# A change to a kernel

A Trainium2 kernel in raw Bass. Each change is traced through the code before it is run; then its result is given, and at the end why.

## The inputs

From the reference program:

~~~python
D_MODEL = 1024
BATCH = 1
SEQ = 512
DEPTH = 2
BLOCK = 128
EPS = 1e-6
HEAD_DIM = 64
SB_HEADS = 8
SW_HEADS = 8
SW_KV_HEADS = 2
SW_GROUP = SW_HEADS // SW_KV_HEADS
WINDOW = 128
SB_WIDTH = SB_HEADS * HEAD_DIM
SW_Q_WIDTH = SW_HEADS * HEAD_DIM
SW_KV_WIDTH = SW_KV_HEADS * HEAD_DIM
EVEN_SPLITS = [SB_WIDTH, SB_WIDTH, SB_WIDTH, SW_Q_WIDTH, SW_KV_WIDTH, SW_KV_WIDTH]
EVEN_IN_WIDTH = sum(EVEN_SPLITS)
EVEN_OUT_WIDTH = SB_WIDTH + SW_Q_WIDTH
REL_BUCKETS = 32
REL_MAX_DIST = 128
MLA_HEADS = 16
MLA_NOPE_DIM = 64
MLA_ROPE_DIM = 32
MLA_V_DIM = 64
MLA_Q_RANK = 384
MLA_KV_RANK = 256
MLA_DOWN_WIDTH = MLA_Q_RANK + MLA_KV_RANK + MLA_ROPE_DIM
ROPE_THETA = 10000.0
FFN_HIDDEN = -(-8 * D_MODEL // (3 * 256)) * 256
N_EVEN = (DEPTH + 1) // 2
N_ODD = DEPTH // 2
F32 = jnp.float32
DEPTH_2 = 1
MIX_DIM = D_MODEL
RWKV_HEADS = 8
RWKV_HEAD_DIM = 64
RWKV_DIM = RWKV_HEADS * RWKV_HEAD_DIM
LORA_W = 64
LORA_A = 64
LORA_G = 128
DIFF_HEADS = 4
DIFF_HEAD_DIM = 64
Q_BLOCK = 128
def setup_inputs(seed=0):
    out = dict(first_inputs(seed))
    for name, value in second_inputs(seed + 1).items():
        if name != "x":
            out[name + "_2"] = value
    return out
def setup_inputs(seed=0):
    import zlib
    import numpy as np
    out = dict(_drawn_inputs(seed))
    spreads = {}
    factors = {'even_sinks': 2.958,
     'mla_q_norm': 8.0,
     'mla_kv_norm': 7.014,
     'k_k_2': 8.0,
     'ln_x_b_2': 5.959,
     'lambda_q1_2': 4.301,
     'lambda_k1_2': 4.157,
     'lambda_q2_2': 5.789,
     'conv_b_2': 3.486}
    for name, (base, spread) in spreads.items():
        noise = np.random.default_rng([zlib.crc32(name.encode()), seed]).standard_normal(out[name].shape)
        drawn = base * np.exp(spread * noise) if base else spread * noise
        out[name] = __import__('jax').numpy.asarray(drawn.astype(out[name].dtype))
    for name, factor in factors.items():
        out[name] = (out[name] * factor).astype(out[name].dtype)
    return out
~~~

## The kernel

This version passes the check below. Parts that the changes do not touch are left out, as marked.

~~~python
from contextlib import ExitStack
import math
import numpy as np
import concourse.bass as bass
from concourse import mybir
F32 = mybir.dt.float32
F32R = mybir.dt.float32r
BF16 = mybir.dt.bfloat16
I32 = mybir.dt.int32
ACT = mybir.ActivationFunctionType
ALU = mybir.AluOpType
AX = mybir.AxisListType
P = 128
SEQ = 512
D = 1024
KT = D // P
ST = SEQ // P
# ... lines 18 to 30 left out
def constants():
    q = np.arange(P)[:, None]
    k = np.arange(P)[None, :]
    cols = []
# ... lines 35 to 130 left out
NORMS = [("even", 8), ("ffn0", 8), ("mla", 8), ("q", 3), ("kv", 2), ("ffn1", 8), ("pre", 8), ("post", 8), ("fpre", 8)]
# ... lines 132 to 137 left out
def build(nc, d, out, scratch, stages):
    units, first = units_of(stages, d)
    NU = len(units)
    norm_use, sq_base, split_base, n_sq, n_split = {}, {}, {}, 0, 0
# ... lines 142 to 155 left out
    with ExitStack() as ctx:
# ... lines 157 to 160 left out
        bank = [ctx.enter_context(nc.psum_tensor(f"bank{i}", [P, 512], F32)) for i in range(8)]
        nconst = d["const_cols"].shape[1]
        con = sb("con", [P, nconst])
# ... lines 164 to 172 left out
        XH = sb("XH", [P, KT, SEQ], F32R)
# ... lines 174 to 207 left out
        setup_loaded = sem("setup_loaded")
# ... lines 209 to 213 left out
        turned = sem("turned")
        turned_out = sem("turned_out")
# ... lines 216 to 225 left out
        sq_ready = sem("sq_ready")
# ... lines 227 to 230 left out
        rstd_ready = sem("rstd_ready")
# ... lines 232 to 235 left out
        norm_hi = sem("norm_hi")
# ... lines 237 to 239 left out
        normed_out = sem("normed_out")
        scaled_out = sem("scaled_out")
# ... lines 242 to 254 left out
        down_ready = sem("down_ready")
# ... lines 256 to 358 left out
        vrow = region(3 * P, 3, P)
# ... lines 360 to 395 left out
        gain_row = arena[:, fin_at:fin_at + D]
        fin = arena[:, fin_at + D:fin_at + D + ST * D].rearrange("p (a n) -> p a n", n=D)
# ... lines 398 to 453 left out
        S = region(512, 2, 4, CH)
# ... lines 455 to 482 left out
        frstd = small[:, 86:90]
# ... lines 484 to 545 left out
        down_base = {s: KT * i for i, s in enumerate(ffn_order)}
# ... lines 547 to 551 left out
            return {"even": (turned_out, 1 + p + 1), "ffn0": (lin_free, out_tiles("even") + p + 1),
                    "mla": (down_added, down_base["ffn0"] + p + 1), "ffn1": (lin_free, out_tiles("mla") + p + 1),
                    "pre": (down_added, down_base["ffn1"] + p + 1), "post": (lin_free, out_tiles("mix2") + p + 1),
                    "fpre": (normed_out, p + 1)}[name]
# ... lines 556 to 558 left out
        def gain_of(name, k):
            return gain12[:, k:k + 1] if name == "pre" else V(GAIN[name][0], GAIN[name][1] + k)
# ... lines 561 to 576 left out
        def units_read():
# ... lines 578 to 580 left out
            for u, (stage, _) in enumerate(units):
# ... lines 582 to 585 left out
                elif stage.endswith("_down") and ffn_name in hid_base:
# ... lines 587 to 589 left out
                    else:
                        read.append((down_ready, down_base[ffn_name] + KT))
# ... lines 592 to 604 left out
        def latent_pair(pp):
# ... lines 606 to 608 left out
            return XH[:, slot, :], XL[:, slot, :]
        LATENT_OUT = (4, 5, 6, 7, 3, 0, 1, 2)
        SCORE = (0, 1, 2, 7)
        def banded_keys(n):
            pair, i = divmod(n, 4)
            tiles = min(i + 1, 2)
            return pair, i, tiles, slice(P * (i + 1 - tiles), P * (i + 1))
# ... lines 616 to 622 left out
        def chunk(n):
            return slice(n * CH, (n + 1) * CH)
        def base_of(h):
            return 64 * (h % 2)
        def side(h):
            return slice(CH * h, CH * (h + 1))
        def quarter(q):
            return slice(BL * q, BL * (q + 1))
# ... lines 631 to 634 left out
        def feature_blocks(x):
            return x.rearrange("p (a b) -> p a b", b=P)
        def token_major(half, t):
            return X[:, 4 * half:4 * half + 4, P * t:P * (t + 1)]
# ... lines 639 to 647 left out
        WSCORE = (4, 5, 6, 2)
        SBOFF = {0: 0, 1: 512, 3: 896, 2: 1024}
        SBANK = {0: (0, 0), 1: (1, 0), 3: (1, 384), 2: (2, 0)}
        SBSET = ((4, 5, 6), (0, 1, 2))
        SBPIECE = (((1, 512, 512), (2, 1024, 256)), ((0, 0, 512),))
        SBOUT = (7, 3)
        KVB = (3, 7)
# ... lines 655 to 662 stand in the diff
                sp.dma_start(dst, src).then_inc(w_loaded[slot], 16)
            def load_plain(u):
                if u >= 2:
                    sp.wait_ge(w_lo_ready, u - 1)
                load(u % 2, units[u][1])
            def by_block(i):
                return inv[i].rearrange("(n q) (r j) -> q r n j", q=4, j=BL)
            def inverse_blocks():
                sp.wait_ge(rw_ak, 4)
                for q in range(4):
                    sp.dma_start(by_block(0)[q], Ak[quarter(q), :, quarter(q % 2)]).then_inc(inv_out, 16)
                sp.wait_ge(inv_out, 64)
                sp.dma_start(Asub.rearrange("p a b -> p (a b)"), inv[0]).then_inc(inv_in, 16)
                sp.wait_ge(inv_solved, 1)
                sp.dma_start(inv[1], XTs.rearrange("p a b -> p (a b)")).then_inc(inv_in, 16)
                sp.wait_ge(inv_solved, 2)
                sp.dma_start(inv[2], Xs.rearrange("p a b -> p (a b)")).then_inc(inv_out, 16)
                sp.wait_ge(inv_in, 32)
                sp.wait_ge(rw_zero, 1)
                for q in range(4):
                    sp.dma_start(XTbd[0][quarter(q), :, quarter(q)], by_block(1)[q][:, 0:16, :]).then_inc(inv_back, 16)
                sp.wait_ge(inv_out, 80)
                for q in range(4):
                    sp.dma_start(Xc[quarter(q), :, :], by_block(2)[q]).then_inc(inv_back, 16)
                sp.wait_ge(rw_zero, 2)
                for q in range(4):
                    sp.dma_start(XTbd[1][quarter(q), :, quarter(q)], by_block(1)[q][:, 16:32, :]).then_inc(inv_late, 16)
            def load_x(f):
                sp.dma_start(xtok[:, :, P * f:P * (f + 1)],
                             d["x"][0].rearrange("(a p) n -> p a n", p=P)[:, :, P * f:P * (f + 1)])\
                    .then_inc(x_loaded[min(f, KT - 2)], 16)
            def half_unit(half):
                rows = slice(KT // 2 * half, KT // 2 * (half + 1))
                return w_raw[:, 0, 1024 * half:1024 * (half + 1)].rearrange("p (t n) -> p t n", n=256), units[0][1][:, rows, :]
            load_x(0)
            sp.dma_start(*half_unit(0)).then_inc(w_first, 16)
            for f in range(1, 4):
                load_x(f)
            sp.dma_start(*half_unit(1)).then_inc(w_loaded[0], 16)
# ... lines 702 to 704 left out
            sp.dma_start(con[:, 2 * P:nconst], d["const_cols"][:, 2 * P:nconst]).then_inc(consts_loaded, 16)
            u = 2
            while u < NU:
                stage = units[u][0]
                if stage.endswith("_up"):
# ... lines 710 to 712 left out
                    with sp.Fori(1, HT // 2) as i:
                        for c, w in enumerate((gate, up)):
                            sp.wait_ge(w_lo_ready, i * 2 + (u + c - 1))
                            load((u + c) % 2, w[:, bass.ds(i * 256, 256)].rearrange("(t p) n -> p t n", p=P))
                    u += HT
                elif stage.startswith("ffn"):
# ... lines 719 to 721 left out
                    with sp.Fori(1, 5) as i:
                        for c in range(2):
                            sp.wait_ge(w_lo_ready, i * 2 + (u + c - 1))
# ... lines 725 to 728 left out
                else:
                    if u == first["mix_out"]:
                        inverse_blocks()
                        sp.wait_ge(rw_al, 2)
                    if u == first["mix_out"] + 1:
                        sp.wait_ge(rw_t, NCH)
                    load_plain(u)
                    u += 1
# ... lines 737 to 744 stand in the diff
                    sp.dma_start(out[0][rows, cols], fin[:, t, cols]).then_inc(stored, 16)
            sp.wait_ge(stored, 16 * 2 * ST)
        @block.gpsimd
        def _(pool):
            links = [0]
            def link(ins):
# ... lines 751 to 753 left out
            def sum_squares(name):
                for k in range(tiles_of[name] - (name == "post")):
                    j = sq_base[name] + k
                    pool.wait_ge(sq_ready, j + 1)
# ... lines 758 to 762 left out
                    else:
                        pool.wait_ge(sq_used, summed(j))
                        pool.tensor_tensor(sq_acc, sq_acc, squares[:, j % 3, :], ALU.add).then_inc(sq_used, 1)
            pool.dma_start(sinks, d["even_sinks"].broadcast_to([P, 8])).then_inc(side_loaded, 16)
            pool.dma_start(tabx[0:32, :], d["rel_bias_table"]).then_inc(side_loaded, 16)
            pool.wait_ge(turned, 9)
            pool.wait_ge(sq_used, ST)
            for parity in range(2):
                rows = slice(64 - 64 * parity, 128 - 64 * parity)
# ... lines 772 to 786 left out
            for s in stages:
# ... lines 788 to 790 left out
                if s in ("ffn0", "ffn1"):
                    sum_squares(s)
                    if s == "ffn1":
                        pool.dma_start(lamv[:, 0:256], d["lambdas"].broadcast_to([P, 256])).then_inc(side_loaded, 16)
                if s == "ffn2":
                    sum_squares("post")
                    at = vcol["ln_ffn_post_2"]
# ... lines 798 to 805 stand in the diff
                if s == "mla":
                    sum_squares("mla")
                    sum_squares("q")
                    sum_squares("kv")
                if s == "mix2":
                    sum_squares("pre")
                    pool.wait_ge(down_added, down_base["ffn1"] + KT)
# ... lines 813 to 816 left out
                    pool.wait_ge(rstd_ready, norm_use["pre"] + 1)
# ... lines 818 to 876 left out
                    inner_rows(0, 1)
                    pool.wait_ge(rw_al, 1)
                    inner_rows(1, NCH)
                    pool.wait_ge(rw_al, 2)
                    for c in range(1, NCH):
                        bonus(c)
                        value_rows(c)
# ... lines 884 to 889 stand in the diff
                act.wait_ge(act_link, links[0])
            def exp_and_log():
                act.preload_act_table_set("natural_log_exp_and_others")
            def split(u):
                if u >= NU:
                    return
                act.wait_ge(w_loaded[u % 2], 16 * (u // 2 + 1))
                if u >= 2:
                    act.wait_ge(*read_of[u - 2])
                for to, frm in split_pieces(u, w_raw, w_hi):
                    last = act.activation(to, frm, ACT.Copy)
                last.then_inc(w_hi_ready, 1)
            def square(j, src, scale):
                if j >= 3:
                    act.wait_ge(sq_used, summed(j - 2))
                act.activation(squares[:, j % 3, :], src, ACT.Square, scale=scale).then_inc(sq_ready, 1)
# ... lines 906 to 909 left out
            def high(name, p):
                k = tile_at(name, p)
                act.wait_ge(*x_ready(name, p))
                act.activation(XH[:, k, :], X[:, k, :], ACT.Copy, scale=gain_of(name, k)).then_inc(norm_hi, 1)
            def feed(name):
                for p in range(KT):
                    high(name, p)
# ... lines 917 to 921 left out
            def up_split():
# ... lines 923 to 925 left out
                act.activation(w_hi[:, u % 2, :], w_raw[:, u % 2, :], ACT.Copy).then_inc(w_hi_ready, 1)
            def turned_kept(k):
                act.wait_ge(turned, 10 + k + 1)
                act.activation(X[:, k, :], bank[TURN_BANK[k]][:, :], ACT.Copy).then_inc(turned_out, 1)
            def own_split(u):
# ... lines 931 to 933 left out
                act.activation(own_hi, w_raw[:, u % 2, :], ACT.Copy).then_inc(w_hi_ready, 1)
            def reciprocal_root(name, to=rstd, eps=epsb[:, 0:1]):
                act.wait_ge(ss_ready, norm_use[name] + 1)
                link(act.activation(to, bank[7][:, :], ACT.Ln, bias=eps))
                act.activation(to, to, ACT.Exp, scale=-0.5).then_inc(rstd_ready, 1)
            def attention(name, between=lambda n: None):
                A = ATT[name]
                groups, g0, h0 = A["list"], A["g0"], A["h0"]
                def evacuate(n):
# ... lines 943 to 948 left out
                    act.activation(PTb[:, g % 2, lo:hi], bank[3 + g % 2][:, lo:hi], ACT.Copy).then_inc(at_pt, 1)
                for n, (h, gi, tiles) in enumerate(groups):
# ... lines 951 to 957 left out
                    for i, k0, nk, c in tiles:
                        last = act.activation(Pb[:, g % 3, c:c + P * nk], src[:, c:c + P * nk], ACT.Exp,
                                              bias=negm[:, hh % 2, i:i + 1],
                                              scale=A["scale"],
# ... lines 962 to 967 left out
            def latent_attention(half):
                A = ATT[f"mla{half}"]
                groups, g0 = A["list"], A["g0"]
                def evacuate(n):
# ... lines 972 to 977 left out
                    act.activation(PTm[:, g % 4, lo:hi], bank[3 + g % 2][:, lo:hi], ACT.Copy).then_inc(at_pt, 1)
                def pair_high(p):
                    act.wait_ge(at_o, g0 + 6 * p + 6)
                    pp = 4 * half + p
                    act.activation(latent_pair(pp)[0], bank[5 + pp % 2][:, :], ACT.Copy).then_inc(ot_hi, 1)
# ... lines 983 to 1000 left out
            def banded_attention():
                def evacuate(n):
# ... lines 1003 to 1006 left out
                    act.activation(PTw[:, n % 4, 0:2 * P * tiles], bank[n % 2][:, 0:2 * P * tiles],
                                   ACT.Copy).then_inc(wn_pt, 1)
                for n in range(16):
# ... lines 1010 to 1013 left out
                    for k in range(2):
                        last = act.activation(Pw[:, n % 4, k, lo:257], Sw[:, n % 2, k, lo:257], ACT.Exp, scale=-1.0,
# ... lines 1016 to 1027 left out
            def even_out_high(m):
                t, at = EVEN_OUT[m]
                act.wait_ge(wn_o, 8 if m < 2 else 16)
                act.activation(XH[:, 4 + t, :], bank[at][:, :], ACT.Copy).then_inc(ot_hi, 1)
            def ln_part(h, piece):
# ... lines 1033 to 1039 left out
                link(act.activation(part, part, ACT.Exp, scale=-1.0))
# ... lines 1041 to 1056 left out
            def out_pair(t):
# ... lines 1058 to 1060 left out
                act.activation(XH[:, t, :], bank[SBOUT[t % 2]][:, :], ACT.Copy).then_inc(sb_ohi, 1)
# ... lines 1062 to 1066 left out
                            highs(name, 0, 5)
                        mean_square(name, 2 * (u - first[stage]) + t)
                    if u == tok_units(stage)[-1]:
                        highs(name, 5, KT)
            def highs(name, k0, k1):
                for k in range(k0, k1):
                    if k < KT - 1:
# ... lines 1074 to 1080 stand in the diff
                    high("even", k)
                act.wait_ge(w_loaded[0], 16)
                act.activation(w_hi[:, 0, 1024:2048], w_raw[:, 0, 1024:2048], ACT.Copy).then_inc(w_hi_ready, 1)
                for k in range(4, KT):
                    high("even", k)
                qkv = tok_units("even_qkv")
                split(qkv[0] + 1)
                for f in range(KT - 1):
                    act.wait_ge(x_loaded[f], 16 if f < KT - 2 else 32)
                for t in range(ST):
                    act.activation(xtok[:, t, :], xtok[:, t, :], ACT.Square,
                                   scale=1.0 / 32, accum_out=xsq[:, t:t + 1]).then_inc(sq_ready, 1)
                reciprocal_root("even")
# ... lines 1094 to 1107 left out
            def ffn_hidden_split(s, u0, j):
                for c in range(2):
                    k = 2 * j + c
                    to = XH[:, k % 4, :] if j else early_hi[:, c, :]
                    act.activation(to, hid[:, k, :], ACT.Copy).then_inc(hs_hi, 1)
            def ffn(s):
                u0, h0 = first[s + "_up"], hid_base[s]
                if s == "ffn2":
                    feed("fpre")
                def up_high(i, last=False):
# ... lines 1118 to 1122 left out
                    act.activation(w_hi[:, (u0 + 1) % 2, :], w_raw[:, (u0 + 1) % 2, :], ACT.Copy).then_inc(w_hi_ready, 1)
                def body(i):
                    for c in range(2):
                        act.wait_ge(g_out, i * 2 + (h0 + c + 1))
                        if s != "ffn2":
# ... lines 1128 to 1130 left out
                        else:
                            act.wait_ge(hid_done, i * 2 + h0)
                            act.activation(cv[:, c, :], raw_u[:, c, :], ACT.Identity, scale=V3(i, c, 2, 0),
                                           bias=VB(i, c, 0)).then_inc(cv_act, 1)
                    if s == "ffn2" and isinstance(i, int) and i == 0:
                        up_high(1)
                    else:
                        act.wait_ge(w_loaded[u0 % 2], i * 16 + 16 * (u0 // 2 + 2))
                        act.wait_ge(g_ready, i * 2 + (h0 + 2))
                        act.activation(w_hi[:, u0 % 2, :], w_raw[:, u0 % 2, :], ACT.Copy).then_inc(w_hi_ready, 1)
                    if s == "ffn2":
                        for c in range(2):
                            act.wait_ge(u_out, i * 2 + (h0 + c + 1))
                            act.activation(cv[:, 2 + c, :], raw_u[:, 2 + c, :], ACT.Identity, scale=V3(i, c, 2, 1),
# ... lines 1145 to 1169 left out
                with act.Fori(0, 4) as i:
                    for c in range(2):
# ... lines 1172 to 1174 left out
                        act.activation(w_hi[:, slot, :], w_raw[:, slot, :], ACT.Copy).then_inc(w_hi_ready, 1)
                        for e in range(2):
                            act.activation(XH[:, 2 * c + e:2 * c + e + 1, :],
                                           hid[:, bass.ds(i * 4 + (4 + 2 * c + e), 1), :], ACT.Copy).then_inc(hs_hi, 1)
# ... lines 1179 to 1188 left out
                if s == "ffn2":
                    for t in range(ST):
                        for n in range(2):
                            i = 2 * t + n
                            act.wait_ge(down_ready, down_base["ffn2"] + i + 1)
                            act.activation(junk[i], bank[i][:, :], ACT.Square, scale=1.0 / 32,
                                           accum_out=fsq[:, i:i + 1]).then_inc(sq_ready, 1)
                        act.wait_ge(out_mean, t + 1)
                        link(act.activation(frstd[:, t:t + 1], fmean[:, t:t + 1], ACT.Ln))
                        act.activation(frstd[:, t:t + 1], frstd[:, t:t + 1], ACT.Exp, scale=-0.5).then_inc(rstd_ready, 1)
            def mla():
# ... lines 1200 to 1212 left out
                for k in range(3):
                    act.wait_ge(xh_free, xh_freed["mla"] + k + 1)
                    act.activation(XH[:, k, :], cq[:, k, :], ACT.Copy, scale=gain_of("q", k)).then_inc(norm_hi, 1)
                reciprocal_root("q", to=rstd1)
                L += 6
                for half in range(2):
                    for u in tok_units(f"mla_q{half}"):
                        split(u + 1)
                        for t in range(4):
                            h = 4 * (u - first[f"mla_q{half}"]) + t
                            act.wait_ge(lin_ready, L + h + 1)
                            act.activation(qc[0:64, h, :], bank[(L + h) % 4][0:64, :], ACT.Copy).then_inc(lin_act, 1)
# ... lines 1225 to 1227 left out
                        if half == 0 and u == first["mla_q0"]:
                            for i in range(2):
                                act.wait_ge(kv_normed, i + 1)
                                act.wait_ge(xh_free, xh_freed["mla"] + 3 + i + 1)
                                act.activation(XH[:, 3 + i, :], cq[:, 3 + i, :], ACT.Copy).then_inc(norm_hi, 1)
                    L += 8
                    for u in tok_units(f"mla_kv{half}"):
                        split(u + 1)
                        for t in range(4):
                            act.wait_ge(lin_ready, L + t + 1)
                            act.activation(kc[0:64, 2 * t, :], bank[(L + t) % 4][0:64, :], ACT.Copy).then_inc(lin_act, 1)
                    if half == 0:
                        act.wait_ge(krope_ready, 1)
                        act.activation(kc[64:128, :, :], krope[64:128, :].unsqueeze(1).broadcast_to([64, 8, SEQ]),
                                       ACT.Copy).then_inc(krope_spread, 1)
# ... lines 1243 to 1245 left out
            def mix2():
# ... lines 1247 to 1257 left out
                act.activation(rstd1, rstd1, ACT.Exp, scale=-0.5).then_inc(first_rstd, 1)
                reciprocal_root("pre", eps=eps2)
                for u in rw:
                    if u > rw[1]:
                        split(u + 1)
                    for t in range(2):
                        j = 2 * (u - rw[0]) + t
                        act.wait_ge(lin_free, L + j + 1)
                        act.activation(rwkv_tile(j), shift[:, j % 3, :], ACT.Identity,
                                       scale=mu1[:, j:j + 1]).then_inc(lin_act, 1)
# ... lines 1268 to 1279 left out
                for t in range(4):
                    if t >= 1:
                        act.wait_ge(rw_keys, t)
                    act.activation(RT[:, 1, :], kk[:, t, :], ACT.Square, scale=V("k_k_2", t)).then_inc(rw_sqs, 1)
# ... lines 1284 to 1292 left out
                    act.activation(RT[:, 0, :], RT[:, 0, :], ACT.Exp, scale=-DS).then_inc(rw_exp, 1)
# ... lines 1294 to 1297 left out
                    act.activation(RT[:, 1, :], RT[:, 1, :], ACT.Exp, scale=-0.5, bias=epsb[:, 2:3]).then_inc(rw_rn, 1)
# ... lines 1299 to 1310 left out
                def token_major(c):
                    act.wait_ge(rw_turn, 2 * c + 1)
                    if c >= 2:
                        act.wait_ge(rw_y, c - 1)
                    act.activation(VAtok[:, c % 2, :, :, :].rearrange("p a t d -> p (a t d)"), bank[6][:, :],
                                   ACT.Copy).then_inc(rw_tok, 1)
                    act.wait_ge(rw_turn, 2 * c + 2)
                    act.activation(KKtok[:, c % 2, :, :], compact(5), ACT.Copy).then_inc(rw_tok, 1)
                def diff_out(t):
                    act.wait_ge(ot_turned, turn_base["mix2"] + t + 1)
                    act.activation(XH[:, 4 + t, :], bank[t][:, :], ACT.Copy, scale=subg).then_inc(ot_hi, 1)
                act.wait_ge(sub_sum, 1)
                link(act.activation(ssd, ssd, ACT.Ln, scale=1.0 / 128, bias=epsb[:, 1:2]))
                act.activation(ssd, ssd, ACT.Exp, scale=-0.5).then_inc(sub_rstd, 1)
# ... lines 1325 to 1328 left out
                for c in range(NCH):
# ... lines 1330 to 1332 left out
                    act.activation(Pn, compact(0), ACT.Copy, scale=-1.0).then_inc(rw_pc, 1)
# ... lines 1334 to 1339 left out
                    act.activation(U, compact(1), ACT.Copy).then_inc(rw_uc, 1)
# ... lines 1341 to 1349 left out
                def group_rstd(t):
# ... lines 1351 to 1355 left out
                    act.activation(XiT[:, t % 2, :], XiT[:, t % 2, :], ACT.Exp, scale=-0.5).then_inc(gn_rstd, 1)
                def group_high(t):
                    act.wait_ge(gn_out, t + 1)
                    act.activation(XH[:, t, :], Xi[:, t % 2, :], ACT.Copy).then_inc(gn_hi, 1)
# ... lines 1360 to 1378 left out
            act.wait_ge(turned_out, 1)
# ... lines 1380 to 1382 left out
        def _(dve):
# ... lines 1384 to 1395 left out
            def low(name, p):
                k = tile_at(name, p)
                dve.wait_ge(norm_hi, split_base[name] + p + 1)
# ... lines 1399 to 1403 left out
            def attention(name, between=lambda n: None):
                A = ATT[name]
# ... lines 1406 to 1419 left out
                    dve.tensor_scalar(negm[:, hh % 2, i0:i1 + 1], rowmax[:, hh % 2, i0:i1 + 1], -A["scale"], None,
                                      ALU.mult).then_inc(at_m, 1)
# ... lines 1422 to 1461 left out
            def banded_attention():
                def maxima(n):
# ... lines 1464 to 1470 left out
                    link(dve.scalar_tensor_tensor(Sw[:, n % 2, :, lo:256], by_key_head(bank[WSCORE[n % 4]], tiles), -0.125,
                                                  two_heads(winbias, pair)[:, :, lo:256], ALU.mult, ALU.add))
# ... lines 1473 to 1489 left out
            def even_out_low(m):
                t, at = EVEN_OUT[m]
                dve.wait_ge(ot_hi, ot_base["even"] + m + 1)
                dve.tensor_tensor(XL[:, 4 + t, :], bank[at][:, :], XH[:, 4 + t, :].bitcast(F32),
                                  ALU.subtract).then_inc(ot_lo, 1)
            def softplus(h, piece):
                dve.wait_ge(sb_ln, 2 * h + piece + 1)
                for b, lo, n in SBPIECE[piece]:
                    last = dve.scalar_tensor_tensor(SBL[h % 4][:, lo:lo + n], bank[SBSET[h % 2][b]][:, 0:n], 0.0,
                                                    SBL[h % 4][:, lo:lo + n], ALU.max, ALU.add)
# ... lines 1500 to 1508 left out
            def out_pair_low(t):
                dve.wait_ge(sb_ohi, t + 1)
                dve.tensor_tensor(XL[:, t, :], bank[SBOUT[t % 2]][:, :], XH[:, t, :].bitcast(F32),
# ... lines 1512 to 1514 left out
                    for piece in range(2):
                        softplus(h, piece)
                        two_parts(h, piece)
                    if h in (5, 7):
                        out_pair_low(h // 2 - 2)
                out_pair_low(2)
            def even():
                for f in range(KT):
                    dve.wait_ge(turned, f + 2)
                    dve.tensor_copy(X[:, f, :], bank[4 + f % 4][:, :]).then_inc(turned_out, 1)
                    if f == 0:
                        low("even", 0)
                    if f == 1:
                        dve.wait_ge(w_hi_ready, 1)
                        first_low(0)
                    if f >= 2:
                        low("even", f - 1)
                    if f == 4:
                        dve.wait_ge(w_hi_ready, 2)
                        first_low(1)
                low("even", KT - 1)
                L = lin_base["even"]
                for u in tok_units("even_qkv"):
                    split(u + 1)
                    j = u - first["even_qkv"]
                    if j == 0:
                        for t in range(ST):
                            dve.wait_ge(sq_ready, t + 1)
                            dve.tensor_scalar(sq_acc[:, P * t:P * (t + 1)], ident, xsq[:, t:t + 1], None, ALU.mult)\
                                .then_inc(sq_used, 1)
                        dve.wait_ge(rstd_ready, norm_use["even"] + 1)
# ... lines 1546 to 1571 left out
                    if j == 0:
# ... lines 1573 to 1585 left out
                        dve.tensor_scalar(mu1, vec[:, vcol["mu_shift_2"]:vcol["mu_shift_2"] + 14], -1.0, 1.0, ALU.mult, ALU.add)
                        dve.tensor_scalar(ka1, vec[:, vcol["k_a_2"]:vcol["k_a_2"] + 4], -1.0, 1.0, ALU.mult, ALU.add)
# ... lines 1588 to 1618 left out
                dve.wait_ge(turned, 10)
                dve.tensor_copy(flat, bank[KVB[0]][:, :]).then_inc(turned_out, 1)
# ... lines 1621 to 1623 left out
            def first_low(half):
                cols = slice(1024 * half, 1024 * (half + 1))
                m = dve.tensor_tensor(w_lo[:, 0, cols], w_raw[:, 0, cols], w_hi[:, 0, cols].bitcast(F32), ALU.subtract)
                m.then_inc(w_lo_ready if half else first_lo, 1)
            def residual(stage, L, name):
                for u in tok_units(stage):
                    split(u + 1)
                    for t in range(2):
# ... lines 1632 to 1638 left out
                        dve.tensor_tensor(X[:, n, :], X[:, n, :], bank[(L + n) % 4][:, :], ALU.add).then_inc(lin_free, 1)
# ... lines 1640 to 1649 left out
            def ffn(s):
# ... lines 1651 to 1702 left out
                dve.wait_ge(rstd_ready, norm_use[s if s != "ffn2" else "fpre"] + 1)
# ... lines 1704 to 1716 left out
                with dve.Fori(0, 4) as i:
                    for c in range(2):
# ... lines 1719 to 1722 left out
                        for e in range(2):
                            j = 2 * c + e
                            dve.wait_ge(hs_hi, i * 4 + (hs0 + j + 1))
                            dve.tensor_tensor(XL[:, j:j + 1, :], hid[:, bass.ds(i * 4 + (4 + j), 1), :],
                                              XH[:, j:j + 1, :].bitcast(F32), ALU.subtract).then_inc(hs_lo, 1)
# ... lines 1728 to 1735 left out
                if s == "ffn2":
# ... lines 1737 to 1741 left out
                for p in range(KT):
                    n = DOWN_ORDER[s][p]
                    dve.wait_ge(down_ready, down_base[s] + p + 1)
                    dve.tensor_tensor(X[:, n, :], X[:, n, :], bank[p][:, :], ALU.add).then_inc(down_added, 1)
# ... lines 1746 to 1748 left out
            def add_normed():
                dve.wait_ge(rstd_ready, norm_use["post"] + 1)
                dve.wait_ge(first_normed, KT)
                for k in range(KT):
                    dve.scalar_tensor_tensor(Y2[:, k, :], Y2[:, k, :], gain_of("post", k), rstd,
                                             ALU.mult, ALU.mult).then_inc(scaled_out, 1)
                    dve.wait_ge(scaled_out, k + 1)
                    dve.tensor_tensor(X[:, k, :], X[:, k, :], Y2[:, k, :], ALU.add).then_inc(normed_out, 1)
# ... lines 1757 to 1761 left out
            def sum_square(k):
                j = sq_base["fpre"] + k
                if k == 0:
                    return
                dve.wait_ge(sq_ready, j + 1)
                if k == 1:
                    dve.wait_ge(ss_ready, norm_use["fpre"])
                    dve.tensor_tensor(sq_acc, squares[:, (j - 1) % 3, :], squares[:, j % 3, :], ALU.add).then_inc(sq_used, 2)
                else:
                    dve.wait_ge(sq_used, summed(j))
                    dve.tensor_tensor(sq_acc, sq_acc, squares[:, j % 3, :], ALU.add).then_inc(sq_used, 1)
# ... lines 1773 to 1789 stand in the diff
                                         ALU.mult, ALU.add).then_inc(cv_one, 1)
                dve.wait_ge(cv_one, i * 4 + (t + 1))
                dve.scalar_tensor_tensor(cv[:, t, 2:SEQ], raw_u[:, t, 0:SEQ - 2], V3(i, c, 0, half), cv[:, t, 2:SEQ],
                                         ALU.mult, ALU.add).then_inc(cv_done, 1)
            def lambda_sums():
                dve.wait_ge(side_loaded, 48)
# ... lines 1796 to 1799 left out
                dve.tensor_reduce(lam[:, 0:2], t, AX.X, ALU.add).then_inc(lam_prod, 1)
            def rope_table():
# ... lines 1802 to 1807 left out
                link(dve.tensor_scalar(t0, tab, 1.0 / (2 * math.pi), turn, ALU.mult, ALU.add))
                link(dve.tensor_scalar(t0, t0, 12582912.0, 12582912.0, ALU.add, ALU.subtract))
# ... lines 1810 to 1812 left out
                link(dve.scalar_tensor_tensor(tab, t0, -c1, tab, ALU.mult, ALU.add))
                link(dve.scalar_tensor_tensor(tab, t0, -c2, tab, ALU.mult, ALU.add))
                link(dve.scalar_tensor_tensor(tab, t0, -c3, tab, ALU.mult, ALU.add))
                link(dve.tensor_scalar(tab, tab, phase, 3.1415925, ALU.add, ALU.min))
                dve.tensor_scalar(tab, tab, -3.1415925, sign, ALU.max, ALU.mult).then_inc(rope_arg, 1)
            def latent_attention(half):
                A = ATT[f"mla{half}"]
# ... lines 1820 to 1853 left out
            def mla():
                L = lin_base["mla"]
                for u in tok_units("mla_down"):
                    split(u + 1)
                    i = u - first["mla_down"]
                    if i == 0:
                        dve.wait_ge(rstd_ready, norm_use["mla"] + 1)
                    for t in range(2):
# ... lines 1862 to 1865 left out
                        else:
                            for k in range(3):
                                dve.wait_ge(norm_hi, split_base["q"] + k + 1)
# ... lines 1869 to 1880 left out
                            dve.tensor_tensor(krope[64:96, :], krope[64:96, :], rtmp[64:96, 0, :],
                                              ALU.add).then_inc(krope_ready, 1)
                        L += 1
                dve.wait_ge(krope_ready, 1)
                for half in range(2):
                    for u in tok_units(f"mla_q{half}"):
                        split(u + 1)
                        for t in range(4):
# ... lines 1889 to 1894 left out
                            if half == 0 and h == 0:
                                dve.wait_ge(rstd_ready, norm_use["kv"] + 1)
# ... lines 1897 to 1899 left out
                        if half == 0 and u == first["mla_q0"]:
                            for n in range(2):
                                dve.wait_ge(norm_hi, split_base["kv"] + n + 1)
# ... lines 1903 to 1921 left out
            def mix2():
# ... lines 1923 to 1926 left out
                for u in tok_units("rwkv_in"):
# ... lines 1928 to 1930 left out
                    if i == 0:
                        second_squares()
                        dve.wait_ge(sq_used, all_summed("pre"))
                        dve.scalar_tensor_tensor(sq_acc2, sq_acc, EPS, sq_acc2, ALU.mult, ALU.add).then_inc(sq_mixed, 1)
                        split(u + 2)
                        dve.wait_ge(rstd_ready, norm_use["pre"] + 1)
# ... lines 1937 to 1993 left out
                for j in range(4):
                    value(j)
                    dve.wait_ge(rw_vm, j + 1)
                    dve.scalar_tensor_tensor(vv[:, j, :], bank[CENTRE[j]][:, :], -1.0 / 64, vv[:, j, :],
                                             ALU.mult, ALU.add).then_inc(rw_vc, 1)
# ... lines 1999 to 2020 left out
            def second_squares():
                for k in range(KT):
                    j = sq_base["pre"] + KT + k
                    dve.wait_ge(sq_ready, j + 1)
# ... lines 2025 to 2027 left out
                    else:
                        dve.tensor_tensor(sq_acc2, sq_acc2, squares[:, j % 3, :], ALU.add).then_inc(sq_used, 1)
            def shifted(j, acts):
                dve.wait_ge(lin_act, acts)
                to = rwkv_tile(j)
                dve.scalar_tensor_tensor(to[:, 1:SEQ], shift[:, j % 3, 0:SEQ - 1], V("mu_shift_2", j),
                                         to[:, 1:SEQ], ALU.mult, ALU.add).then_inc(shift_in, 1)
# ... lines 2035 to 2058 left out
            def rwkv_chunks():
# ... lines 2060 to 2090 left out
                for c in range(NCH):
# ... lines 2092 to 2107 left out
                    dve.tensor_tensor(y, y, compact(3), ALU.add).then_inc(rw_yc, 1)
# ... lines 2109 to 2146 left out
        def _(pe):
# ... lines 2148 to 2225 left out
            def attention(name, between=lambda n: None):
                A = ATT[name]
# ... lines 2228 to 2279 left out
            def latent_attention(half, L):
                A = ATT[f"mla{half}"]
# ... lines 2282 to 2432 left out
            def even():
# ... lines 2434 to 2672 left out
            def mla():
                L = lin_base["mla"]
                pe.wait_ge(down_added, down_base["ffn0"] + 4)
                for u in tok_units("mla_down"):
                    i = u - first["mla_down"]
                    unit(u)
                    if i == 0:
                        feature_pair(u, 256, (whole(0), whole(P)), L, "mla")
                        L += 2
                        pe.wait_ge(down_added, down_base["ffn0"] + KT)
# ... lines 2683 to 2691 left out
                for half in range(2):
                    for u in tok_units(f"mla_q{half}"):
                        unit(u)
                        for t in range(4):
                            free(L)
                            if half == 0 and t == 0 and u == first["mla_q0"]:
                                pe.wait_ge(norm_lo, split_base["q"] + 3)
# ... lines 2699 to 2702 left out
                    for u in tok_units(f"mla_kv{half}"):
                        unit(u)
                        if half == 0:
                            pe.wait_ge(norm_lo, split_base["kv"] + 2)
                        for t in range(4):
                            free(L)
                            feature_tile(u, 2, D, whole(P * t), P, 3, L).then_inc(lin_ready, 1)
# ... lines 2710 to 2722 left out
            def mix2():
                L = lin_base["mix2"]
                pe.wait_ge(down_added, down_base["ffn1"] + 4)
                for u in tok_units("rwkv_in"):
# ... lines 2727 to 2731 left out
                    else:
                        for t in range(2):
# ... lines 2734 to 2736 left out
                            if j == 1 and t == 0:
                                pe.wait_ge(down_added, down_base["ffn1"] + KT)
                                pe.wait_ge(rstd_ready, norm_use["pre"])
# ... lines 2740 to 2774 left out
                pe.wait_ge(rstd_ready, norm_use["post"])
                pe.wait_ge(sq_used, all_summed("post"))
                pe.matmul(bank[7][:, :], C("ones"), sq_acc, start=True, stop=False)
                pe.wait_ge(sq_ready, LAST_POST + 1)
# ... lines 2779 to 2946 left out
            def group_norm(L):
# ... lines 2948 to 2960 left out
                def rows(k, start=False, stop=False):
                    for t in range(2):
                        for j, (w, x) in enumerate(((hi, XH), (hi, XL), (lo, XH))):
# ... lines 2964 to 2976 left out
                gate(2)
                rows(6)
                variance(3)
                gate(3)
                rows(7)
                for k in range(4):
# ... lines 2983 to 2989 stand in the diff
                m = pe.transpose(bank[0][:, P * j:P * (j + 1)], vrow[:, j, :], ident)
            m.then_inc(turned, 1)
            for s in stages:
                {"even": even, "mla": mla, "mix2": mix2}.get(s, lambda: ffn(s))()
NAMES = ["x", "positions", "attn_norm", "ffn_norm", "even_w_in", "even_sinks", "even_w_out", "rel_bias_table",
         "mla_w_down", "mla_q_norm", "mla_w_uq", "mla_kv_norm", "mla_w_ukv", "mla_w_o", "ffn_w_gate", "ffn_w_up",
# ... lines 2996 to 2998 left out
def kernel(**inputs):
# ... lines 3000 to 3005 left out
    arrays["vec_rows"] = np.concatenate(rows)
    arrays["lambdas"] = np.concatenate([np.asarray(inputs[n]).reshape(1, -1) for n in LAMBDAS], 1)
    arrays["const_cols"] = constants()
# ... lines 3009 to 3013 left out
    out = nc.dram_tensor("out", (1, SEQ, D), F32, kind="ExternalOutput").ap()
# ... lines 3015 to 3017 left out
~~~

## The check

Each version is built for the chip and then run in the instruction-level simulator with its race detector on. The run must end, and the outputs must be finite and agree with the reference within bounds. A version can fail by a data race, a semaphore race, a deadlock, NaN or inf, wrong values, a read of memory that it has not written, or a refusal by the build. The simulator fills memory that was never written with NaN and refuses most reads of bytes that still belong to an earlier tile.

## Change 1, to the kernel above

~~~diff
--- before.py
+++ after.py
@@ -655,8 +655,6 @@
         block = ctx.enter_context(nc.Block())
         @block.sync
         def _(sp):
-            sp.dma_start(con[:, 0:2 * P], d["const_cols"][:, 0:2 * P]).then_inc(setup_loaded, 16)
-            sp.dma_start(vrow[:, :, :], d["vec_rows"].rearrange("(a p) n -> p a n", p=P)).then_inc(setup_loaded, 16)
             def load(slot, src):
                 kt, n = src.shape[1], src.shape[2]
                 dst = w_raw[:, slot, 0:kt * n].rearrange("p (t n) -> p t n", n=n)
@@ -737,8 +735,8 @@
             for t in range(ST):
                 rows = slice(P * t, P * (t + 1))
                 for n in range(2):
-                    if t == ST - 1 and n == 1:
-                        sp.wait_ge(normed_out, KT + 1)
+                    if t == ST - 1:
+                        sp.wait_ge(normed_out, KT + n + 1)
                     else:
                         sp.wait_ge(out_added, 2 * t + n + 1)
                     cols = slice(512 * n, 512 * (n + 1))
@@ -798,8 +796,8 @@
                     gains = d["vec_rows"][at:at + KT, :].rearrange("a p -> (a p)").unsqueeze(0)
                     pool.wait_ge(normed_out, KT)
                     pool.dma_start(gain_row, gains.broadcast_to([P, D])).then_inc(side_loaded, 16)
-                    for t in range(ST):
-                        for n in range(2 if t < ST - 1 else 1):
+                    for t in range(ST - 1):
+                        for n in range(2):
                             o = feature_blocks(fin[:, t, 512 * n:512 * (n + 1)])
                             pool.wait_ge(scaled_out, KT + 2 * t + n + 1)
                             pool.tensor_tensor(o, o, token_major(n, t), ALU.add).then_inc(out_added, 1)
@@ -884,6 +882,8 @@
         @block.scalar
         def _(act):
             links = [0]
+            act.dma_start(con[:, 0:2 * P], d["const_cols"][:, 0:2 * P]).then_inc(setup_loaded, 16)
+            act.dma_start(vrow[:, :, :], d["vec_rows"].rearrange("(a p) n -> p a n", p=P)).then_inc(setup_loaded, 16)
             def link(ins):
                 links[0] += 1
                 ins.then_inc(act_link, 1)
@@ -1074,7 +1074,9 @@
                         act.wait_ge(xh_free, xh_freed[name] + k + 1)
                     high(name, k)
             def even():
-                high("even", 0)
+                act.wait_ge(turned, 2)
+                act.wait_ge(turned_out, 1)
+                act.activation(XH[:, 0, :], bank[4][:, :], ACT.Copy, scale=gain_of("even", 0)).then_inc(norm_hi, 1)
                 act.wait_ge(w_first, 16)
                 act.activation(w_hi[:, 0, 0:1024], w_raw[:, 0, 0:1024], ACT.Copy).then_inc(w_hi_ready, 1)
                 for k in range(1, 4):
@@ -1773,17 +1775,29 @@
             def last_norm():
                 dve.wait_ge(side_loaded, 64)
                 for t in range(ST):
+                    if t == ST - 1:
+                        for n in range(2):
+                            cols = slice(512 * n, 512 * (n + 1))
+                            dve.wait_ge(down_ready, down_base["ffn2"] + 2 * t + n + 1)
+                            dve.tensor_tensor(fin[:, t, cols], bank[2 * t + n][:, :], gain_row[:, cols], ALU.mult)\
+                               .then_inc(scaled_out, 1)
                     dve.wait_ge(sq_ready, n_sq + 2 * t + 2)
                     dve.scalar_tensor_tensor(fmean[:, t:t + 1], fsq[:, 2 * t:2 * t + 1], EPS, fsq[:, 2 * t + 1:2 * t + 2],
                                              ALU.add, ALU.add).then_inc(out_mean, 1)
+                    if t == ST - 1:
+                        break
                     dve.wait_ge(rstd_ready, len(NORMS) + t + 1)
                     for n in range(2):
                         cols = slice(512 * n, 512 * (n + 1))
                         dve.scalar_tensor_tensor(fin[:, t, cols], bank[2 * t + n][:, :], frstd[:, t:t + 1],
                                                  gain_row[:, cols], ALU.mult, ALU.mult).then_inc(scaled_out, 1)
-                o = feature_blocks(fin[:, ST - 1, 512:D])
+                t = ST - 1
                 dve.wait_ge(scaled_out, KT + 2 * ST)
-                dve.tensor_tensor(o, o, token_major(1, ST - 1), ALU.add).then_inc(normed_out, 1)
+                dve.wait_ge(rstd_ready, len(NORMS) + ST)
+                for n in range(2):
+                    o = feature_blocks(fin[:, t, 512 * n:512 * (n + 1)])
+                    dve.scalar_tensor_tensor(o, o, frstd[:, t:t + 1], token_major(n, t), ALU.mult, ALU.add)\
+                       .then_inc(normed_out, 1)
             def taps(i, c, half, t):
                 dve.wait_ge(cv_act, i * 4 + (t + 1))
                 dve.scalar_tensor_tensor(cv[:, t, 1:SEQ], raw_u[:, t, 0:SEQ - 1], V3(i, c, 1, half), cv[:, t, 1:SEQ],
@@ -2983,7 +2997,7 @@
                     pe.wait_ge(gn_lo, k + 1)
                     rows(k, stop=(k == 3))
             pe.wait_ge(setup_ready, 1)
-            for j in range(5):
+            for j in range(4):
                 pe.matmul(bank[2][:, 0:2 * P], sq_acc[:, 0:P], sq_acc[:, 0:2 * P], start=True, stop=True)
             pe.wait_ge(setup_loaded, 32)
             for j in range(3):
~~~

### Trace

1. The hunks in order.
 - Sync: the DMAs into `con[:, 0:2 * P]` and `vrow` leave this queue (`setup_loaded`, 2 × 16).
 - Sync tail: the last two stores wait `normed_out` KT+1 and KT+2.
 - Gpsimd tail: the adds cover t = 0..2 only (`fin`, `out_added`).
 - Scalar: the two setup DMAs are issued here.
 - Scalar `even()`: the first high part reads `bank[4]` instead of `X[:, 0, :]`, after `turned` 2 and `turned_out` 1.
 - Vector `last_norm`: for t = 3, banks 6 and 7 are multiplied by `gain_row` before the root is known. The root and the residual are applied afterwards.
 - Tensor: the dummy matmuls into `bank[2]` go from 5 to 4.

2. Setup DMAs. Destinations, sources and counts are unchanged: 16 + 16 = 32, and `pe.wait_ge(setup_loaded, 32)` needs the full total. Completion order does not matter at a full total. By the Trainium skill's DMA page, SP and ACT may both issue plain copies. The transfers head the Activation queue and depend on no wait there. The remaining `con` transfer on sync writes columns from 2P and uses `consts_loaded`, so it neither overlaps nor shares the count. Readers wait on the semaphore rather than on sync's order. This closes.

3. Dummy matmuls. Each has `start=True, stop=True` into the same columns of `bank[2]`. Removing one changes neither the result nor a count, because no increment is attached. The operands `sq_acc` are still behind `setup_ready`.

4. Final counts. `add_normed` raises `normed_out` to KT = 8. `last_norm` then raises it to 9 and 10. Sync waits 9 for n = 0 and 10 for n = 1. For t = 0..2, gpsimd gives `out_added` 1..6 and sync asks 2t+n+1 = 1..6. The sum of `stored` remains 8 × 16. No consumer is short.

5. `scaled_out`. It starts at 8 from `add_normed`. The t = 0 trip gives 9 and 10, t = 1 gives 11 and 12, t = 2 gives 13 and 14. At t = 3 the early products give 15 and 16. Gpsimd's last wait is KT + 4 + 1 + 1 = 14. The vector wait KT + 2·ST = 16 covers both products before they are read back. That is the needed same-engine wait between the writer of `fin[:, 3]` and its reader.

6. The arithmetic. Before: bank · rstd · gain + X. Now: (bank · gain), then `o * frstd + token_major`. These agree apart from rounding. `frstd[:, 3:4]` is guarded by `rstd_ready` at `len(NORMS) + ST`. The scalar engine raises that after `out_mean` 4, which the vector engine raises before the `break`. No cycle arises: the early products need only `down_ready`. The multiply has one PSUM input and one SBUF input, and its fp32 output goes to SBUF. The fused operation has only SBUF inputs. `gain_row` is behind `side_loaded` 64. All operands are legal.

7. Question: are banks 6 and 7 touched by another engine during the early product? The scalar code for t = 3 is `act.wait_ge(down_ready, down_base["ffn2"] + i + 1)` and then `act.activation(junk[i], bank[i][:, :], ACT.Square, ...)` with i = 6, 7. The new vector code waits the same value, `down_base["ffn2"] + 2 * t + n + 1`, and reads `bank[2 * t + n]`, the same bank. For i = 6 both wait `down_base + 7`. Once it arrives, both engines may read all four quadrants of bank 6. In the old code the vector read followed `rstd_ready`, which follows the squares through `sq_ready` and `out_mean`. In the new code `sq_ready` is waited after the products. Nothing orders the pair. The Trainium skill's PSUM page says a ScalarE read with a VectorE read in one bank and quadrant raises the collision, reads against reads included. This stays open as a bank conflict.

8. The scalar engine must finish `out_mean` 3 and the third root before squaring bank 6, and the vector engine must finish `rstd_ready` and the t = 2 scaling before its product. Those are unrelated pieces of work after the third root, so both may reach bank 6 at nearby times. The timing is not fixed, but no semaphore separates them.

9. First high part. The scalar engine waits `turned` 2 and `turned_out` 1. The vector engine at f = 0 waits `turned` 0 + 2 = 2 and runs `dve.tensor_copy(X[:, 0, :], bank[4][:, :])`. Both become ready on the same increment, over the same whole bank. Formerly `x_ready("even", 0)` was `turned_out` 2, so the scalar read came after the copy and touched SBUF. Now the scalar wait asks only for 1, which precedes the copy's own increment. This is the same conflict as in step 7, and it comes at the very start.

10. Does the value or gain fail here? `turned_out` 1 comes before the copy at f = 0 and was part of the old threshold, so `gain_of("even", 0)` is still ready. Bank 4 holds the transposed x tile that X receives, so the values agree. `norm_hi` still counts one, and `low("even", 0)` waits it before subtracting from X.

11. Reuse of bank 4. At f = 4 the vector engine reads `bank[4 + f % 4]` = bank 4 again, so the tensor engine rewrites it in between. A guard of `turned_out` 2 would cover the vector copy but not the new scalar read. A guard of 3 would cover it, since `low("even", 0)` waits `norm_hi` before the f = 1 copy. The deciding tensor lines are left out, so this remains only a possible second race.

12. Other readers. For t = 0..2 the vector reads still follow the squares. The surrounding printed code separates scalar and vector use of one bank, for example `even_out_low` waits `ot_hi`, and `out_pair_low` waits `sb_ohi`. The two new places lack such an edge.

13. Weighing. Counts, arithmetic, operands and progress all hold, so deadlock, wrong values and refusal are unlikely. The fault met first is the unordered access to bank 4 at the start, ready on one shared increment. Banks 6 and 7 at the tail come next. The forecast is a data race as a PSUM bank conflict. The remaining doubt is whether the detector flags two reads, and whether the unseen guard on bank 4 covers the scalar read.

Verdict before the run: it fails with a data race (chance of passing: 36 in 100).

### Result

The version failed with a data race.

~~~text
PsumBankConflict: PSUM bank conflict (core 0): Activation READ(bank4) and the earlier DVE READ(bank4) both use PSUM bank 4, partitions 0-31, and nothing orders them: the earlier instruction is DVE instruction #9 and engine Activation is only synchronized with DVE instructions through #8.
Prior Instruction I-2996 : DVE TensorCopy wait:S[turned]>=2 out=[dt.float32@X_set:[[4096, 128], [1, 512]]] in=[dt.float32@bank4_set:[[512, 128], [1, 512]]]  update:S[turned_out]++1
Current Instruction I-861 : ACT Activation wait:S[turned_out]>=1 out=[dt.float32r@XH_set:[[4096, 128], [1, 512]]] in=[dt.float32@bank4_set:[[512, 128], [1, 512]], 0, dt.float32@vec_set:[[384, 128], [1, 1]], 0] func=ActivationFunctionType.Copy  update:S[norm_hi]++1
~~~

## Trying a fix

Step 9 found this fault: I-2996 is the vector `tensor_copy` of bank 4, and I-861 the scalar high part with `turned_out` 1. Vector must wait `norm_hi` before copying, then `turned_out` 2 before `low`, whose copy edge came through scalar. Step 7's banks 6 and 7 need `sq_ready` per square.

~~~diff
--- before.py
+++ after.py
@@ -1524,6 +1524,9 @@
                 for f in range(KT):
                     dve.wait_ge(turned, f + 2)
+                    if f == 0:
+                        dve.wait_ge(norm_hi, split_base["even"] + 1)
                     dve.tensor_copy(X[:, f, :], bank[4 + f % 4][:, :]).then_inc(turned_out, 1)
                     if f == 0:
+                        dve.wait_ge(turned_out, 2)
                         low("even", 0)
                     if f == 1:
@@ -1779,5 +1782,5 @@
                         for n in range(2):
                             cols = slice(512 * n, 512 * (n + 1))
-                            dve.wait_ge(down_ready, down_base["ffn2"] + 2 * t + n + 1)
+                            dve.wait_ge(sq_ready, n_sq + 2 * t + n + 1)
                             dve.tensor_tensor(fin[:, t, cols], bank[2 * t + n][:, :], gain_row[:, cols], ALU.mult)\
                                .then_inc(scaled_out, 1)
~~~

The scalar read of bank 4 now precedes the vector copy, so a tensor guard of `turned_out` 2 covers both readers. Scalar needs only `turned` 2 and `turned_out` 1, so no cycle arises. Each tail product follows the square of its own bank, and no count changes. The remaining risk is the first early product: it may write `fin[:, 3]` while bank 7 is still being filled, and left-out arena users could object. That seems unlikely. Chance of passing: 86 in 100.

The patched version passed the check.

The run confirms that the new reads of banks 4, 6 and 7 are now ordered; the patched version was not run on a chip. The patch cures the fault. The first vector copy now waits for the scalar read, and both tail products still precede `out_mean` 4, although the bank 7 product could follow it. The text before the patch says that the vector engine must wait for `norm_hi`, but that is one of two possible orders. A scalar wait for `turned_out` 2 would also separate the reads of bank 4, at the price of putting the scalar read after the copy again. The tail hunk and the wait for `turned_out` 2 were not tested alone. The `low` edge and the tensor guard are guesses at left-out lines.

## Why change 1 failed

The rule comes from the message and from the Trainium skill's PSUM page: two engines must not use one bank and quadrant at once, two reads included. Before the change, the `x_ready` threshold of 1 + 0 + 1 = 2 placed the scalar instruction after the copy, and it read `X`, not PSUM. At the tail, `sq_ready`, `out_mean` and `rstd_ready` placed the vector reads after the squares.

A chip can be harmed as well. The page gives status 1004 and mostly wrong data for colliding ScalarE and VectorE reads. Both reads of bank 4 wait for the same `turned` value, so overlap is likely, though not run on a chip.

The trace in hindsight. The forecast was right. Step 9 decided it, with the exact bank and both thresholds.

Step 10 is incomplete: `norm_hi` formerly also implied that the copy into `X[:, 0, :]` had finished, and the change broke that link. The wait for `turned_out` 2 restores it in the patched version. The subtraction in `low` is left out, so that hazard is only likely.

The message settles the doubt about two reads. The second fault, in steps 7 and 8, was not reported; the patched version orders those reads too, so no run showed it alone. The bank 4 reuse in step 11 rested on left-out tensor lines. The `sq_acc` part of step 3 and the readiness of the gain in step 10 rested on other left-out lines.

To carry over. When a read is moved from an SBUF copy to the PSUM bank behind it, and another engine makes the copy, check that the two reads are ordered wherever they share a quadrant of the bank. When a PSUM read is moved ahead of a wait, as at the tail, check which other engine's access to that bank and quadrant the wait kept apart from it. Check also which later waits relied on the old read coming after the copy.
